# A change to a kernel

A Trainium2 kernel in Tile. Each change is traced through the code before it is run; then its result is given, and at the end why.

## The inputs

From the reference program:

~~~python
D_MODEL = 1024
BATCH = 1
SEQ = 512
DEPTH = 2
DEC_BATCH = 8
DEC_SEQ = 8
PAST_LEN = 512
PAGE_SIZE = 128
N_A = DEPTH // 2
N_B = DEPTH - N_A
N_HEADS = 8
HEAD_DIM = 64
V_DIM = 2 * HEAD_DIM
QK_WIDTH = 2 * N_HEADS * HEAD_DIM
V_WIDTH = N_HEADS * V_DIM
CONV_W = 31
_FF_RAW = -(-8 * D_MODEL // 3)
D_FF = -(-_FF_RAW // 256) * 256
N_BUCKETS = 32
MAX_DISTANCE = 128
Q_BLOCK = 128
EPS = 1e-6
kernel_name = "yoco_conformer_diffattn_decoder_step"
_drawn_inputs = setup_inputs
def setup_inputs(seed: int = 0) -> dict:
    key = jax.random.key(seed)
    ks = iter(jax.random.split(key, 48))
    def nrm(shape, scale):
        return jax.random.normal(next(ks), shape, jnp.float32) * scale
    def gain(shape):
        return 1.0 + nrm(shape, 0.02)
    n_pages = PAST_LEN // PAGE_SIZE
    n_used = DEC_BATCH * n_pages
    n_pool = n_used + max(1, n_used // 4)
    perm = jax.random.permutation(next(ks), n_pool)
    page_table = perm[:n_used].reshape(DEC_BATCH, n_pages).astype(jnp.int32)
    d_in = D_MODEL ** -0.5
    return {
        'x_prompt': nrm((BATCH, SEQ, D_MODEL), 1.0),
        'x_sample': nrm((DEC_BATCH, DEC_SEQ, D_MODEL), 1.0),
        'state_conv': nrm((N_A, DEC_BATCH, CONV_W - 1, D_MODEL), 0.5),
        'cache_k': nrm((n_pool, PAGE_SIZE, N_HEADS, 2, HEAD_DIM), 1.0),
        'cache_v': nrm((n_pool, PAGE_SIZE, N_HEADS, V_DIM), 1.0),
        'page_table': page_table,
        'rel_bias': nrm((N_BUCKETS, N_HEADS), 0.5),
        'conv_norm': gain((N_A, D_MODEL)),
        'w_pw1': nrm((N_A, D_MODEL, 2 * D_MODEL), d_in),
        'b_pw1': nrm((N_A, 2 * D_MODEL), 0.02),
        'w_dw': nrm((N_A, CONV_W, D_MODEL), CONV_W ** -0.5),
        'b_dw': nrm((N_A, D_MODEL), 0.02),
        'conv_mid_norm': gain((N_A, D_MODEL)),
        'w_pw2': nrm((N_A, D_MODEL, D_MODEL), d_in),
        'b_pw2': nrm((N_A, D_MODEL), 0.02),
        'kv_norm': gain((D_MODEL,)),
        'w_kv': nrm((D_MODEL, QK_WIDTH + V_WIDTH), d_in),
        'k_norm': gain((HEAD_DIM,)),
        'attn_norm': gain((N_B, D_MODEL)),
        'w_q': nrm((N_B, D_MODEL, QK_WIDTH), d_in),
        'q_norm': gain((N_B, HEAD_DIM)),
        'lambda_q1': nrm((N_B, HEAD_DIM), 0.1),
        'lambda_k1': nrm((N_B, HEAD_DIM), 0.1),
        'lambda_q2': nrm((N_B, HEAD_DIM), 0.1),
        'lambda_k2': nrm((N_B, HEAD_DIM), 0.1),
        'sub_norm': gain((N_B, V_DIM)),
        'w_o': nrm((N_B, V_WIDTH, D_MODEL), V_WIDTH ** -0.5),
        'ffn_norm': gain((DEPTH, D_MODEL)),
        'w_gate': nrm((DEPTH, D_MODEL, D_FF), d_in),
        'w_up': nrm((DEPTH, D_MODEL, D_FF), d_in),
        'w_down': nrm((DEPTH, D_FF, D_MODEL), D_FF ** -0.5),
    }
def setup_inputs(seed=0):
    import zlib
    import numpy as np
    out = dict(_drawn_inputs(seed))
    spreads = {}
    factors = {'conv_norm': 2.668,
     'conv_mid_norm': 3.064,
     'kv_norm': 2.841,
     'k_norm': 2.86,
     'attn_norm': 5.511,
     'q_norm': 5.643,
     'lambda_q1': 3.891,
     'lambda_k1': 6.571,
     'sub_norm': 6.339,
     'ffn_norm': 3.099}
    for name, (base, spread) in spreads.items():
        noise = np.random.default_rng([zlib.crc32(name.encode()), seed]).standard_normal(out[name].shape)
        drawn = base * np.exp(spread * noise) if base else spread * noise
        out[name] = __import__('jax').numpy.asarray(drawn.astype(out[name].dtype))
    for name, factor in factors.items():
        out[name] = (out[name] * factor).astype(out[name].dtype)
    return out
~~~

## The kernel

This version passes the check below. Parts that the changes do not touch are left out, as marked.

~~~python
import math
import concourse.bass as bass
import concourse.tile as tile
from concourse import mybir
F32 = mybir.dt.float32
F32R = mybir.dt.float32r
I32 = mybir.dt.int32
AF = mybir.ActivationFunctionType
ALU = mybir.AluOpType
AX = mybir.AxisListType
PSUM = bass.MemoryType.PSUM
DRAM = bass.MemoryType.DRAM
D = 1024
KT = 8
TP = 512
TS = 64
T = TP + TS
HN = T // 2
H = 8
CW = 31
NF = 22
FGROUPS = (8, 7, 7)
EPS = 1e-6
LAM_INIT = 0.8 - 0.6 * math.exp(-0.3 * 1)
# ... lines 25 to 30 stand in the diff
    nc = tc.nc
    from contextlib import ExitStack
    ctx = ExitStack()
    with ctx:
        pool = lambda name, bufs=1, **k: ctx.enter_context(tc.tile_pool(name=name, bufs=bufs, **k))
# ... lines 36 to 41 left out
        drp = pool("dr", 1, space=DRAM)
        def ps():
            return psp.tile([128, 512], F32, name="ps")
        def tt():
            return tmp.tile([128, 640], F32, name="t")
        def sm(n=8):
            t = small.tile([128, 16], F32, name="sm")
# ... lines 49 to 59 stand in the diff
        ones = const.tile([128, 128], F32, name="ones")
        nc.vector.memset(ones, 1.0)
        mhalf = const.tile([128, 8], F32, name="mhalf")
        nc.vector.memset(mhalf, -0.5)
        cvec = const.tile([128, 1], F32, name="cvec")
        nlam = const.tile([128, 1], F32, name="nlam")
        gq8 = const.tile([128, 1], F32, name="gq8")
# ... lines 67 to 69 left out
        def col(i):
            return vec[:, i:i + 1]
        def split_w(src, n, gains=None):
            raw = wp.tile([128, 1024], F32, name="raw", bufs=9)
            nc.sync.dma_start(out=raw[:, :n], in_=src)
            hi = wp.tile([128, 1024], F32R, name="whi", bufs=2)
            lo = wp.tile([128, 1024], F32R, name="wlo", bufs=2)
            if gains is None:
                nc.scalar.copy(out=hi[:, :n], in_=raw[:, :n])
                nc.vector.tensor_tensor(out=lo[:, :n], in0=raw[:, :n], in1=hi[:, :n].bitcast(F32),
                                        op=ALU.subtract)
            else:
                w = n // len(gains)
                for i, g in enumerate(gains):
                    s = slice(i * w, (i + 1) * w)
                    nc.scalar.activation(out=hi[:, s], in_=raw[:, s], func=AF.Copy, scale=g)
                    nc.vector.scalar_tensor_tensor(out=lo[:, s], in0=raw[:, s], scalar=g,
                                                   in1=hi[:, s].bitcast(F32), op0=ALU.mult, op1=ALU.subtract)
            return hi, lo
        def mm_tile(whi, wlo, nk, xhi, xlo, k0=0):
            p = (ps(), ps())
            for k in range(nk):
                wh = whi[:, k * 128:(k + 1) * 128]
                wl = wlo[:, k * 128:(k + 1) * 128]
                for w, x, last in ((wh, xhi, 0), (wh, xlo, 0), (wl, xhi, 1)):
                    for hf in range(2):
                        nc.tensor.matmul(p[hf][:, :HN], lhsT=w, rhs=x[:, k, hf * HN:(hf + 1) * HN],
                                         start=(k == 0 and w is wh and x is xhi),
                                         stop=(k == nk - 1 and last == 1))
            return p
        def new_x(pl, suffix=""):
            return (pl.tile([128, KT, T], F32R, name="xhi" + suffix), pl.tile([128, KT, T], F32R, name="xlo" + suffix))
        def split_x(xhi, xlo, k, src, g=None):
            if g is None:
                nc.scalar.copy(out=xhi[:, k, :], in_=src)
                nc.vector.tensor_tensor(out=xlo[:, k, :], in0=src, in1=xhi[:, k, :].bitcast(F32), op=ALU.subtract)
            else:
                nc.scalar.activation(out=xhi[:, k, :], in_=src, func=AF.Copy, scale=g)
                nc.vector.scalar_tensor_tensor(out=xlo[:, k, :], in0=src, scalar=g,
                                               in1=xhi[:, k, :].bitcast(F32), op0=ALU.mult, op1=ALU.subtract)
        class Stats:
# ... lines 111 to 114 left out
            def add(self, src):
                if self.n == 0:
                    nc.scalar.activation(out=self.acc[:, :T], in_=src, func=AF.Square)
                else:
                    sq = tt()
                    nc.scalar.activation(out=sq[:, :T], in_=src, func=AF.Square)
                    nc.gpsimd.tensor_tensor(out=self.acc[:, :T], in0=self.acc[:, :T], in1=sq[:, :T], op=ALU.add)
                self.n += 1
            def tok(self):
                p = ps()
                for b in range(5):
                    nc.tensor.matmul(p[:, b:b + 1], lhsT=self.acc[:, b * 128:(b + 1) * 128], rhs=ones[:, 0:1],
                                     start=True, stop=True)
                ms = sm()
                nc.vector.tensor_scalar(out=ms[:, :5], in0=p[:, :5], scalar1=1.0 / D, scalar2=EPS,
                                        op0=ALU.mult, op1=ALU.add)
# ... lines 131 to 138 stand in the diff
                    in0=ident.rearrange("p (o c) -> p o c", o=1).broadcast_to([128, 5, 128]),
                    in1=r[:, 0:5].rearrange("p (b o) -> p b o", o=1).broadcast_to([128, 5, 128]), op=ALU.mult)
                R = tt()
                for hf in range(2):
                    p = ps()
                    nc.tensor.matmul(p[:, :HN], lhsT=ones, rhs=dg[:, hf * HN:(hf + 1) * HN], start=True, stop=True)
                    nc.scalar.copy(out=R[:, hf * HN:(hf + 1) * HN], in_=p[:, :HN])
                return R
        def mul_R(out, p, R):
            for hf in range(2):
                s = slice(hf * HN, (hf + 1) * HN)
                nc.vector.tensor_tensor(out=out[:, s], in0=p[hf][:, :HN], in1=R[:, s], op=ALU.mult)
        def add_h(out, p, h):
# ... lines 152 to 188 stand in the diff
            mkp = sload("mk_p", [H, 640])
            rel4 = sload("rel4", [128, H])
            ohs = sload("oh_s", [128, 2, 576])
# ... lines 192 to 194 left out
            vrow = sp.tile([H, 640], F32, name="vrow")
            for s, n in ((0, 512), (512, 128)):
# ... lines 197 to 203 stand in the diff
                    nc.vector.tensor_tensor(
                        out=lt[:, hf, :, c, :],
                        in0=rel4.rearrange("p (h o) -> p h o", o=1).broadcast_to([128, H, 8]),
                        in1=dmk[:, hf, :].rearrange("p (o t) -> p o t", o=1).broadcast_to([128, H, 8]), op=ALU.mult)
            p = ps()
            p2 = ps()
# ... lines 210 to 221 left out
            le = sp.tile([128, 2], F32, name="le")
            nc.vector.tensor_reduce(out=le, in_=ld, axis=AX.X, op=ALU.add)
            nc.scalar.activation(out=le, in_=le, func=AF.Exp)
            nc.vector.tensor_scalar(out=nlam, in0=le[:, 1:2], scalar1=le[:, 0:1], scalar2=-LAM_INIT,
                                    op0=ALU.subtract, op1=ALU.add)
            nc.vector.scalar_tensor_tensor(out=cvec, in0=sel[:, 1:2], scalar=nlam, in1=sel[:, 0:1],
# ... lines 228 to 310 stand in the diff
                    for k in range(KT):
                        (nc.vector if k % 3 < 2 else nc.gpsimd).tensor_tensor(
                            out=c[:, k, :], in0=c[:, k, :], in1=R[:, :T], op=ALU.mult)
                        nc.scalar.activation(out=c[:, k, :], in_=c[:, k, :], func=AF.Silu, scale=col(V_MID + k))
                        split_x(shi, slo, k, c[:, k, :])
                    xhi, xlo = new_x(actp)
                    st = Stats()
# ... lines 318 to 327 left out
            def last0(m, p):
                if m == 0:
                    xh2.extend(new_x(actp))
                    st2.append(Stats())
                hn = tt()
# ... lines 333 to 339 stand in the diff
        with tc.tile_pool(name="kvq", bufs=1) as kp:
            kT = kp.tile([128, H, T], F32, name="kT")
            qT = kp.tile([128, H, TP], F32, name="qT")
            vv = kp.tile([128, 5, 1024], F32, name="vv")
# ... lines 344 to 349 stand in the diff
                    hi, lo = split_w(A["w_kvq"][idx, k2], 1024, [col(gain + 2 * k2), col(gain + 2 * k2 + 1)])
                    for kk in range(2):
                        k = 2 * k2 + kk
                        wh, wl = hi[:, kk * 512:(kk + 1) * 512], lo[:, kk * 512:(kk + 1) * 512]
                        for b in range(5):
                            n = 128 if b < 4 else 64
                            bs = slice(b * 128, b * 128 + n)
# ... lines 357 to 364 stand in the diff
                def evac_v(b, n, p):
                    dst = vv[:n, b, hf * 512:(hf + 1) * 512]
                    if b % 2 == 0:
                        nc.scalar.activation(out=dst, in_=p[:n, :], func=AF.Copy, scale=rt[0][:n, b:b + 1])
                    else:
# ... lines 370 to 378 stand in the diff
                nc.scalar.activation(out=sq[:n, :512], in_=raw[:n, :512], func=AF.Square)
                ss = sm()
                nc.vector.tensor_reduce(out=ss[:n], in_=sq[:n, :512].rearrange("p (g d) -> p g d", g=8),
                                        axis=AX.X, op=ALU.add)
                nc.vector.tensor_scalar(out=ss[:n], in0=ss[:n], scalar1=1.0 / 64, scalar2=EPS,
                                        op0=ALU.mult, op1=ALU.add)
                rk = sm()
                nc.gpsimd.tensor_tensor(out=rk[:n], in0=ss[:n], in1=mhalf[:n, :8], op=ALU.pow)
                nc.vector.tensor_tensor(
# ... lines 388 to 412 stand in the diff
                                rows = slice(64 * cc, 64 * cc + 64)
                                o = (h_ % 2) * 16 + cc * 8
                                nc.scalar.activation(
# ... lines 416 to 422 stand in the diff
                    K = []
                    V = []
                    for j in range(4):
                        r = nc.sync.value_load(pt[0:1, 4 * b + j:4 * b + j + 1], min_val=0, max_val=39)
                        kt = wp.tile([128, 1024], F32, name="raw", bufs=9)
                        nc.sync.dma_start(out=kt, in_=A["ck"][bass.ds(r, 1)].rearrange("o p n -> p (o n)"))
                        vt = wp.tile([128, 1024], F32, name="raw", bufs=9)
# ... lines 430 to 433 left out
                    for pg in range(4):
                        for par in range(2):
                            for j in range(4):
                                h_ = 2 * j + par
# ... lines 438 to 440 left out
                    for par in range(2):
                        for j in range(4):
                            h_ = 2 * j + par
# ... lines 444 to 449 left out
                    nc.vector.tensor_tensor_reduce(out=t[:, 512:576], in0=s2[:, :64], in1=nbias[:, b, :], scale=1.0,
                                                   scalar=m[:, 0:1], op0=ALU.add, op1=ALU.max, accum_out=m[:, 1:2])
                    nc.vector.tensor_scalar(out=m[:, 2:3], in0=m[:, 1:2], scalar1=-1.0, scalar2=None, op0=ALU.mult)
                    nc.scalar.activation(out=t[:, :T], in_=t[:, :T], func=AF.Exp, bias=m[:, 2:3],
                                         accum_out=m[:, 3:4])
                    nc.vector.reciprocal(out=m[:, 4:5], in_=m[:, 3:4])
# ... lines 456 to 461 stand in the diff
                        n = 128 if k < 4 else 64
                        nc.tensor.matmul(pav[:n, k, :], lhsT=t[:, k * 128:k * 128 + n], rhs=cs, start=True, stop=True)
# ... lines 464 to 469 stand in the diff
                        for k in range(5):
                            for j in range(4):
                                h_ = 4 * g + j
                                es = slice(h_ * 128, (h_ + 1) * 128)
                                if k < 4:
                                    l, r = aT[:, k, 8 * h_:8 * h_ + 32], V[k][:, es]
# ... lines 476 to 482 left out
                    nc.vector.tensor_reduce(out=ss[:, :2], in_=sq[:, :256].rearrange("p (g e) -> p g e", g=2),
                                            axis=AX.X, op=ALU.add)
                    nc.vector.tensor_scalar(out=ss[:, 2:4], in0=ss[:, 0:2], scalar1=1.0 / 128, scalar2=EPS,
                                            op0=ALU.mult, op1=ALU.add)
                    nc.gpsimd.tensor_tensor(out=ss[:, 4:6], in0=ss[:, 2:4], in1=mhalf[:, :2], op=ALU.pow)
                    on = tt()
# ... lines 489 to 494 stand in the diff
                                            identity=ident)
                    src = pT[:, :256].rearrange("p (h t) -> p h t", h=8)[:, :, 0:8]
                    dst = slice(TP + b, T, 8)
# ... lines 498 to 542 stand in the diff
                    nc.vector.reciprocal(out=r0[:, :4], in_=pr[:, :4])
                    sq = tt()
                    nc.scalar.activation(out=sq[:, :512], in_=po, func=AF.Square)
                    ss = sm()
# ... lines 547 to 550 left out
                    nc.vector.tensor_scalar(out=ss[:, 4:8], in0=ss[:, :4], scalar1=1.0 / 128, scalar2=EPS,
                                            op0=ALU.mult, op1=ALU.add)
                    sc = sm()
                    nc.gpsimd.tensor_tensor(out=sc[:, :4], in0=ss[:, 4:8], in1=mhalf[:, :4], op=ALU.pow)
                    nc.vector.tensor_tensor(out=sc[:, 4:8], in0=sc[:, :4], in1=r0[:, :4], op=ALU.mult)
                    on = tt()
# ... lines 557 to 562 stand in the diff
                                            identity=ident)
# ... lines 564 to 573 stand in the diff
            st = Stats()
            for m in range(KT):
                nc.scalar.dma_start(out=h[:, m, :], in_=hspill[m])
                p = mm_tile(*split_w(A["w_o"][m], 1024), KT, xhi, xlo)
                add_h(h[:, m, :], p, h[:, m, :])
                split_x(yhi, ylo, m, h[:, m, :], col(V_FFN1 + m))
                st.add(h[:, m, :])
# ... lines 581 to 587 stand in the diff
    f = np.float32
    nf = np.maximum(n, 1).astype(f)
    large = 16 + (np.log(nf / f(16)) / f(math.log(128 / 16)) * f(16)).astype(np.int32)
    return np.where(n < 16, n, np.minimum(large, 31))
def _constants():
    import numpy as np
    f = np.float32
    C = {}
# ... lines 596 to 602 left out
    cc = (p // 8) % 2
# ... lines 604 to 626 left out
    C["dmask"] = np.ascontiguousarray(np.tile(np.eye(32, dtype=f), (4, 1)))
    return C
def _layout(i):
# ... lines 630 to 645 left out
    wd = i["w_dw"][0]
# ... lines 647 to 649 left out
    L["w1"] = ca(wtiles(i["w_pw1"][0]).reshape(2, KT, 128, D).transpose(1, 0, 2, 3))
    L["w2"] = wtiles(i["w_pw2"][0])
    L["w_gu"] = ca(np.stack([np.stack([wtiles(i["w_gate"][l]), wtiles(i["w_up"][l])], 1) for l in range(2)], 0))
    L["w_dn"] = ca(np.stack([wtiles(i["w_down"][l]) for l in range(2)], 0))
# ... lines 654 to 665 left out
_OUT = {"yT": (KT, 128, T), "csp": (KT, 128, 30), "css": (KT, 128, 240), "kT": (128, H, T), "vp": (TP, D),
        "vs": (TS, D)}
def kernel(**inputs):
# ... lines 669 to 673 left out
    A = {k: nc.dram_tensor("in_" + k, a.shape, mybir.dt.from_np(a.dtype), kind="ExternalInput").ap()
         for k, a in arrays.items()}
    O = {k: nc.dram_tensor("out_" + k, s, F32, kind="ExternalOutput").ap() for k, s in _OUT.items()}
# ... lines 677 to 691 left out
~~~

## The check

Each version is built for the chip and then run in the instruction-level simulator with its race detector on. The run must end, and the outputs must be finite and agree with the reference within bounds. A version can fail by a data race, a semaphore race, a deadlock, NaN or inf, wrong values, a read of memory that it has not written, or a refusal by the build. The simulator fills memory that was never written with NaN and refuses most reads of bytes that still belong to an earlier tile. Tile gives a tile its slot at its first write; tiles of one tag take their slots in the order in which the code first writes them, while other ready work may be reordered; a deadlock over slots is found when the kernel is built.

## Change 1, to the kernel above

~~~diff
--- before.py
+++ after.py
@@ -25,6 +25,7 @@
 UP = 544
 US = 39 * 8
 PE_TILES = (3, 4, 5, 6, 7)
+NTAP = 13
 V_CONV, V_BPW1, V_BDW, V_MID, V_BPW2, V_KV, V_ATT, V_FFN0, V_FFN1, V_K, V_Q, V_SUB, NVEC = (
     0, 8, 24, 32, 40, 48, 56, 64, 72, 80, 81, 82, 83)
 def build(tc, A, O):
@@ -49,11 +50,11 @@
             return t[:, :n]
         def cload(name, shape, dt=F32):
             t = const.tile(shape, dt, name="c_" + name)
-            nc.scalar.dma_start(out=t, in_=A[name])
+            nc.gpsimd.dma_start(out=t, in_=A[name])
             return t
+        vec = cload("vec", [128, NVEC])
         ident = cload("ident", [128, 128])
         rev = cload("rev", [128, 128])
-        vec = cload("vec", [128, NVEC])
         comb = cload("comb", [128, 88])
         sel = cload("sel", [128, 2])
         pt = cload("pt", [1, 32], I32)
@@ -131,8 +132,9 @@
                 r = const.tile([128, 8], F32, name="rtok", bufs=2)
                 nc.gpsimd.tensor_tensor(out=r[:, :5], in0=ms[:, :5], in1=mhalf[:, :5], op=ALU.pow)
                 return r
-            def bcast(self):
-                r = self.tok()
+            def bcast(self, r=None):
+                if r is None:
+                    r = self.tok()
                 dg = tt()
                 nc.vector.tensor_tensor(
                     out=dg.rearrange("p (b c) -> p b c", b=5),
@@ -152,37 +154,12 @@
             for hf in range(2):
                 s = slice(hf * HN, (hf + 1) * HN)
                 nc.vector.tensor_tensor(out=out[:, s], in0=p[hf][:, :HN], in1=h[:, s], op=ALU.add)
-        def ffn(l, xhi, xlo, st, h, last):
-            R = None
-            f0 = 0
-            with tc.tile_pool(name=f"hid{l}", bufs=1) as hp:
-                for gi, gn in enumerate(FGROUPS):
-                    hhi = hp.tile([128, 8, T], F32R, name="hhi")
-                    hlo = hp.tile([128, 8, T], F32R, name="hlo")
-                    for f in range(gn):
-                        pg = mm_tile(*split_w(A["w_gu"][l, f0 + f, 0], 1024), KT, xhi, xlo)
-                        pu = mm_tile(*split_w(A["w_gu"][l, f0 + f, 1], 1024), KT, xhi, xlo)
-                        if R is None:
-                            R = st.bcast()
-                        g = tt()
-                        mul_R(g, pg, R)
-                        nc.scalar.activation(out=g[:, :T], in_=g[:, :T], func=AF.Silu)
-                        u = tt()
-                        mul_R(u, pu, R)
-                        nc.vector.tensor_tensor(out=u[:, :T], in0=u[:, :T], in1=g[:, :T], op=ALU.mult)
-                        split_x(hhi, hlo, f, u[:, :T])
-                    for m in range(KT):
-                        p = mm_tile(*split_w(A["w_dn"][l, m, :, f0 * 128:(f0 + gn) * 128], gn * 128), gn, hhi, hlo)
-                        if gi < len(FGROUPS) - 1:
-                            add_h(h[:, m, :], p, h[:, m, :])
-                        else:
-                            last(m, p)
-                    f0 += gn
         skew = drp.tile([H, 640], F32, name="skew")
-        with tc.tile_pool(name="setup", bufs=1) as sp:
+        def tables():
+          with tc.tile_pool(name="setup", bufs=1, side="right") as sp:
             def sload(name, shape):
                 t = sp.tile(shape, F32, name="s_" + name)
-                nc.gpsimd.dma_start(out=t, in_=A[name])
+                nc.sync.dma_start(out=t, in_=A[name])
                 return t
             rel = sload("rel", [32, H])
             ohp = sload("oh_p", [32, 640])
@@ -197,7 +174,7 @@
                 p = ps()
                 nc.tensor.matmul(p[:H, :n], lhsT=rel, rhs=ohp[:, s:s + n], start=True, stop=True)
                 nc.vector.tensor_tensor(out=vrow[:, s:s + n], in0=p[:H, :n], in1=mkp[:, s:s + n], op=ALU.add)
-            nc.gpsimd.dma_start(out=skew, in_=vrow)
+            nc.sync.dma_start(out=skew, in_=vrow)
             lt = sp.tile([128, 2, H, 2, 8], F32, name="lt")
             for hf in range(2):
                 for c in range(2):
@@ -228,83 +205,139 @@
                                            op0=ALU.mult, op1=ALU.add)
             nc.vector.tensor_scalar(out=gq8, in0=col(V_Q), scalar1=0.125, scalar2=None, op0=ALU.mult)
             nc.vector.tensor_scalar(out=gsub, in0=col(V_SUB), scalar1=1.0 - LAM_INIT, scalar2=None, op0=ALU.mult)
+        def ffn(l, xhi, xlo, st, h, last):
+            R = None
+            f0 = 0
+            with tc.tile_pool(name=f"hid{l}", bufs=1) as hp:
+                for gi, gn in enumerate(FGROUPS):
+                    hhi = hp.tile([128, 8, T], F32R, name="hhi")
+                    hlo = hp.tile([128, 8, T], F32R, name="hlo")
+                    for f in range(gn):
+                        pg = mm_tile(*split_w(A["w_gu"][l, f0 + f, 0], 1024), KT, xhi, xlo)
+                        if R is None:
+                            r = st.tok()
+                        pu = mm_tile(*split_w(A["w_gu"][l, f0 + f, 1], 1024), KT, xhi, xlo)
+                        if R is None:
+                            R = st.bcast(r)
+                            if l == 0:
+                                tables()
+                        g = tt()
+                        mul_R(g, pg, R)
+                        nc.scalar.activation(out=g[:, :T], in_=g[:, :T], func=AF.Silu)
+                        u = tt()
+                        mul_R(u, pu, R)
+                        nc.vector.tensor_tensor(out=u[:, :T], in0=u[:, :T], in1=g[:, :T], op=ALU.mult)
+                        split_x(hhi, hlo, f, u[:, :T])
+                    for m in range(KT):
+                        p = mm_tile(*split_w(A["w_dn"][l, m, :, f0 * 128:(f0 + gn) * 128], gn * 128), gn, hhi, hlo)
+                        if gi < len(FGROUPS) - 1:
+                            add_h(h[:, m, :], p, h[:, m, :])
+                        else:
+                            last(m, p)
+                    f0 += gn
         hspill = drp.tile([KT, 128, T], F32, name="hspill")
         with tc.tile_pool(name="h0", bufs=1) as hp0:
             h = hp0.tile([128, KT, T], F32, name="h")
             xhi, xlo = new_x(actp)
             st = Stats()
+            w0 = split_w(A["w1"][0, 0], 1024)
             for k in range(KT):
-                (nc.sync if k % 2 == 0 else nc.scalar).dma_start(out=h[:, k, :], in_=A["xT"][k])
+                nc.scalar.dma_start(out=h[:, k, :], in_=A["xT"][k])
+            for k in range(KT):
                 split_x(xhi, xlo, k, h[:, k, :], col(V_CONV + k))
-                st.add(h[:, k, :])
             with tc.tile_pool(name="cv", bufs=1) as cvp:
                 c = cvp.tile([128, KT, T], F32, name="c")
                 smid = Stats()
                 with tc.tile_pool(name="u", bufs=2) as up:
                     wd = up.tile([128, KT, CW], F32, name="wd", bufs=1)
-                    nc.gpsimd.dma_start(out=wd, in_=A["wd"])
+                    nc.sync.dma_start(out=wd, in_=A["wd"])
                     wd4 = up.tile([128, KT, 32], F32, name="wd4", bufs=1)
-                    nc.gpsimd.dma_start(out=wd4, in_=A["wd4"])
+                    nc.sync.dma_start(out=wd4, in_=A["wd4"])
                     dmask = up.tile([128, 32], F32, name="dmask", bufs=1)
-                    nc.gpsimd.dma_start(out=dmask, in_=A["dmask"])
+                    nc.sync.dma_start(out=dmask, in_=A["dmask"])
+                    pend = []
+                    def conv_pe(d, sw, u4):
+                        pa, pb = ps(), ps()
+                        for (pp, off, st_, n) in ((pa, 0, 4, TP), (pb, 540, 32, TS)):
+                            for a in range(8):
+                                for j in range(4):
+                                    nc.tensor.matmul(pp[32 * j:32 * j + 32, :n], lhsT=sw[:, a * 4 + j, :],
+                                                     rhs=u4[:, j, off + st_ * a:off + st_ * a + n],
+                                                     start=(a == 0), stop=(a == 7))
+                        nc.scalar.activation(out=c[:, d, :TP], in_=pa, func=AF.Identity, bias=col(V_BDW + d))
+                        nc.scalar.activation(out=c[:, d, TP:], in_=pb[:, :TS], func=AF.Identity,
+                                             bias=col(V_BDW + d))
+                        smid.add(c[:, d, :])
+                    dve = []
+                    def taps(n):
+                        for _ in range(min(n, len(dve))):
+                            dve.pop(0)()
+                    def tap(d, u, w, o, s, n, st_):
+                        def go():
+                            src = u[:, o + w * st_:o + w * st_ + n]
+                            dst = c[:, d, s:s + n]
+                            if w == 0:
+                                nc.vector.tensor_scalar(out=dst, in0=src, scalar1=wd[:, d, 0:1],
+                                                        scalar2=col(V_BDW + d), op0=ALU.mult, op1=ALU.add)
+                            else:
+                                nc.vector.scalar_tensor_tensor(out=dst, in0=src, scalar=wd[:, d, w:w + 1],
+                                                               in1=dst, op0=ALU.mult, op1=ALU.add)
+                            if w == CW - 1 and s > 0:
+                                smid.add(c[:, d, :])
+                        return go
                     R = None
                     for d in range(KT):
                         u = up.tile([128, UP + US], F32, name="u", bufs=4)
                         nc.gpsimd.memset(u[:, 0:30], 0.0)
                         nc.gpsimd.memset(u[:, 542:544], 0.0)
                         nc.gpsimd.memset(u[:, UP + 304:UP + 312], 0.0)
-                        nc.gpsimd.dma_start(out=u[:, UP:UP + 240], in_=A["state"][d])
-                        pv = mm_tile(*split_w(A["w1"][d, 0], 1024), KT, xhi, xlo)
+                        nc.sync.dma_start(out=u[:, UP:UP + 240], in_=A["state"][d])
+                        pv = mm_tile(*(w0 if d == 0 else split_w(A["w1"][d, 0], 1024)), KT, xhi, xlo)
+                        if d == 0:
+                            for k in range(KT):
+                                st.add(h[:, k, :])
+                        taps(NTAP)
                         pg = mm_tile(*split_w(A["w1"][d, 1], 1024), KT, xhi, xlo)
                         if R is None:
                             R = st.bcast()
-                        with tc.high_priority():
-                            g = tt()
-                            mul_R(g, pg, R)
-                            nc.scalar.activation(out=g[:, :T], in_=g[:, :T], func=AF.Sigmoid, bias=col(V_BPW1 + 8 + d))
-                            v = tt()
-                            mul_R(v, pv, R)
-                            for o, s, n in ((30, 0, TP), (UP + 240, TP, TS)):
-                                nc.vector.scalar_tensor_tensor(
-                                    out=u[:, o:o + n], in0=v[:, s:s + n], scalar=col(V_BPW1 + d), in1=g[:, s:s + n],
-                                    op0=ALU.add, op1=ALU.mult)
-                        nc.gpsimd.dma_start(out=O["csp"][d], in_=u[:, 512:542])
-                        nc.gpsimd.dma_start(out=O["css"][d], in_=u[:, UP + 64:UP + 304])
+                        if len(pend) > 1:
+                            conv_pe(*pend.pop(0))
+                        g = tt()
+                        mul_R(g, pg, R)
+                        nc.scalar.activation(out=g[:, :T], in_=g[:, :T], func=AF.Sigmoid, bias=col(V_BPW1 + 8 + d))
+                        v = tt()
+                        mul_R(v, pv, R)
+                        for o, s, n in ((30, 0, TP), (UP + 240, TP, TS)):
+                            nc.vector.scalar_tensor_tensor(
+                                out=u[:, o:o + n], in0=v[:, s:s + n], scalar=col(V_BPW1 + d), in1=g[:, s:s + n],
+                                op0=ALU.add, op1=ALU.mult)
+                        nc.sync.dma_start(out=O["csp"][d], in_=u[:, 512:542])
+                        nc.sync.dma_start(out=O["css"][d], in_=u[:, UP + 64:UP + 304])
                         if d in PE_TILES:
                             u4 = up.tile([128, 4, 540 + 288], F32, name="u4")
-                            for s in range(4):
-                                for j in range(4):
-                                    nc.gpsimd.dma_start(out=u4[32 * s:32 * s + 32, j, 0:540],
-                                                        in_=u[32 * j:32 * j + 32, s:s + 540])
-                                    nc.gpsimd.dma_start(out=u4[32 * s:32 * s + 32, j, 540:828],
-                                                        in_=u[32 * j:32 * j + 32, UP + 8 * s:UP + 8 * s + 288])
+                            us = drp.tile([128, UP + US], F32, name="us", bufs=3)
+                            nc.sync.dma_start(out=us, in_=u)
+                            for j in range(4):
+                                for dst, o, st_, n in ((0, 0, 1, 540), (540, UP, 8, 288)):
+                                    src = us[32 * j:32 * j + 32, o:o + n]
+                                    nc.sync.dma_start(
+                                        out=u4[:, j, dst:dst + n],
+                                        in_=bass.AP(tensor=src.tensor, offset=src.offset,
+                                                    ap=[[st_, 4], [UP + US, 32], [1, n]]))
                             sw = up.tile([128, 32, 32], F32, name="sw")
                             nc.gpsimd.tensor_tensor(
                                 out=sw, in0=dmask.rearrange("p (o c) -> p o c", o=1).broadcast_to([128, 32, 32]),
                                 in1=wd4[:, d, :].rearrange("p (a o) -> p a o", o=1).broadcast_to([128, 32, 32]),
                                 op=ALU.mult)
-                            pa, pb = ps(), ps()
-                            for (pp, off, st_, n) in ((pa, 0, 4, TP), (pb, 540, 32, TS)):
-                                for a in range(8):
-                                    for j in range(4):
-                                        nc.tensor.matmul(pp[32 * j:32 * j + 32, :n], lhsT=sw[:, a * 4 + j, :],
-                                                         rhs=u4[:, j, off + st_ * a:off + st_ * a + n],
-                                                         start=(a == 0), stop=(a == 7))
-                            nc.scalar.activation(out=c[:, d, :TP], in_=pa, func=AF.Identity, bias=col(V_BDW + d))
-                            nc.scalar.activation(out=c[:, d, TP:], in_=pb[:, :TS], func=AF.Identity,
-                                                 bias=col(V_BDW + d))
+                            pend.append((d, sw, u4))
                         else:
                             for w in range(CW):
                                 for o, s, n, st_ in ((0, 0, TP, 1), (UP, TP, TS, 8)):
-                                    src = u[:, o + w * st_:o + w * st_ + n]
-                                    dst = c[:, d, s:s + n]
-                                    if w == 0:
-                                        nc.vector.tensor_scalar(out=dst, in0=src, scalar1=wd[:, d, 0:1],
-                                                                scalar2=col(V_BDW + d), op0=ALU.mult, op1=ALU.add)
-                                    else:
-                                        nc.vector.scalar_tensor_tensor(out=dst, in0=src, scalar=wd[:, d, w:w + 1],
-                                                                       in1=dst, op0=ALU.mult, op1=ALU.add)
-                        smid.add(c[:, d, :])
+                                    dve.append(tap(d, u, w, o, s, n, st_))
+                        taps(NTAP)
+                    while pend:
+                        conv_pe(*pend.pop(0))
+                    taps(1000)
                 R = smid.bcast()
                 with tc.tile_pool(name="s", bufs=1) as sp2:
                     shi, slo = new_x(sp2, "b")
@@ -333,7 +366,7 @@
                 add_h(hn, p, h[:, m, :])
                 split_x(xh2[0], xh2[1], m, hn[:, :T])
                 st2[0].add(hn[:, :T])
-                nc.gpsimd.dma_start(out=hspill[m], in_=hn[:, :T])
+                nc.sync.dma_start(out=hspill[m], in_=hn[:, :T])
             ffn(0, xhi, xlo, st, h, last0)
         xhi, xlo = xh2
         st = st2[0]
@@ -344,6 +377,7 @@
             qz = kp.tile([128, 8, H, 32], F32, name="qz")
             nc.gpsimd.memset(qz, 0.0)
             rt = [None]
+            late = []
             def proj(idx, gain, evac):
                 P5 = [ps() for _ in range(5)]
                 for k2 in range(4):
@@ -357,8 +391,12 @@
                             nc.tensor.matmul(P5[b][:n, :], lhsT=xhi[:, k, bs], rhs=wh, start=(k == 0), stop=False)
                             nc.tensor.matmul(P5[b][:n, :], lhsT=xhi[:, k, bs], rhs=wl, start=False, stop=False)
                             nc.tensor.matmul(P5[b][:n, :], lhsT=xlo[:, k, bs], rhs=wh, start=False, stop=(k == KT - 1))
-                if rt[0] is None:
-                    rt[0] = st.tok()
+                    if rt[0] is None:
+                        rt[0] = st.tok()
+                    if k2 >= 1:
+                        for _ in range(2):
+                            if late:
+                                late.pop(0)()
                 for b in range(5):
                     evac(b, 128 if b < 4 else 64, P5[b])
             for hf in range(2):
@@ -370,9 +408,9 @@
                         nc.vector.tensor_scalar(out=dst, in0=p[:n, :], scalar1=rt[0][:n, b:b + 1], scalar2=None,
                                                 op0=ALU.mult)
                 proj(2 + hf, V_KV, evac_v)
-            nc.gpsimd.dma_start(out=O["vp"].rearrange("(b p) e -> p b e", p=128), in_=vv[:, 0:4, :])
-            nc.gpsimd.dma_start(out=O["vs"], in_=vv[:64, 4, :])
-            def headnorm(b, n, p, perm):
+            nc.sync.dma_start(out=O["vp"].rearrange("(b p) e -> p b e", p=128), in_=vv[:, 0:4, :])
+            nc.sync.dma_start(out=O["vs"], in_=vv[:64, 4, :])
+            def headnorm(b, n, p, perm, done):
                 raw = tt()
                 nc.scalar.activation(out=raw[:n, :512], in_=p[:n, :], func=AF.Copy, scale=rt[0][:n, b:b + 1])
                 sq = tt()
@@ -388,25 +426,25 @@
                     out=raw[:n, :512].rearrange("p (g d) -> p g d", g=8),
                     in0=raw[:n, :512].rearrange("p (g d) -> p g d", g=8),
                     in1=rk[:n].rearrange("p (g o) -> p g o", o=1).broadcast_to([n, 8, 64]), op=ALU.mult)
-                pT = ps()
-                for i in range(4):
-                    nc.tensor.transpose(out=pT[:, i * 128:i * 128 + n], in_=raw[:n, i * 128:(i + 1) * 128],
-                                        identity=perm[:n, :n])
-                return pT.rearrange("p (i t) -> p i t", i=4)[:, :, :n]
-            for hf in range(2):
-                def evac_k(b, n, p):
-                    pT = headnorm(b, n, p, ident)
-                    nc.scalar.activation(out=kT[:, 4 * hf:4 * hf + 4, b * 128:b * 128 + n], in_=pT, func=AF.Copy,
-                                         scale=col(V_K))
-                proj(hf, V_KV, evac_k)
-            nc.gpsimd.dma_start(out=O["kT"], in_=kT)
-            for hf in range(2):
-                def evac_q(b, n, p):
-                    pT = headnorm(b, n, p, rev if b < 4 else ident)
-                    if b < 4:
-                        nc.scalar.activation(out=qT[:, 4 * hf:4 * hf + 4, b * 128:(b + 1) * 128], in_=pT,
-                                             func=AF.Copy, scale=gq8)
-                    else:
+                def turn():
+                    pT = ps()
+                    for i in range(4):
+                        nc.tensor.transpose(out=pT[:, i * 128:i * 128 + n], in_=raw[:n, i * 128:(i + 1) * 128],
+                                            identity=perm[:n, :n])
+                    done(pT.rearrange("p (i t) -> p i t", i=4)[:, :, :n])
+                late.append(turn)
+            def evac_k(hf):
+                def done(b, n):
+                    return lambda pT: nc.scalar.activation(out=kT[:, 4 * hf:4 * hf + 4, b * 128:b * 128 + n], in_=pT,
+                                                           func=AF.Copy, scale=col(V_K))
+                return lambda b, n, p: headnorm(b, n, p, ident, done(b, n))
+            def evac_q(hf):
+                def done(b):
+                    def go(pT):
+                        if b < 4:
+                            nc.scalar.activation(out=qT[:, 4 * hf:4 * hf + 4, b * 128:(b + 1) * 128], in_=pT,
+                                                 func=AF.Copy, scale=gq8)
+                            return
                         for i in range(4):
                             h_ = 4 * hf + i
                             for cc in range(2):
@@ -416,7 +454,13 @@
                                     out=qz[rows, :, h_, o:o + 8],
                                     in_=pT[rows, i, :].rearrange("p (t b) -> p b t", b=8),
                                     func=AF.Copy, scale=gq8[rows])
-                proj(4 + hf, V_ATT, evac_q)
+                    return go
+                return lambda b, n, p: headnorm(b, n, p, rev if b < 4 else ident, done(b))
+            proj(0, V_KV, evac_k(0))
+            proj(1, V_KV, evac_k(1))
+            proj(4, V_ATT, evac_q(0))
+            nc.sync.dma_start(out=O["kT"], in_=kT)
+            proj(5, V_ATT, evac_q(1))
             xhi, xlo = new_x(actp)
             with tc.tile_pool(name="att", bufs=2) as ap_:
                 def sample(b):
@@ -456,6 +500,8 @@
                     cs = small.tile([128, 88], F32, name="cs", bufs=2)
                     nc.vector.tensor_scalar(out=cs, in0=comb, scalar1=m[:, 4:5], scalar2=cvec,
                                             op0=ALU.mult, op1=ALU.mult)
+                    yield
+                    yield
                     pa = ps()
                     pav = pa[:, :440].rearrange("p (k n) -> p k n", k=5)
                     for k in range(5):
@@ -464,6 +510,7 @@
                     aT = ap_.tile([128, 5, 88], F32, name="aTs")
                     nc.scalar.copy(out=aT[:, 0:4, :], in_=pav[:, 0:4, :])
                     nc.scalar.copy(out=aT[:64, 4, :], in_=pav[:64, 4, :])
+                    yield
                     po = ps()
                     pov = po[:, :256].rearrange("p (g e) -> p g e", g=2)
                     for g in range(2):
@@ -489,6 +536,8 @@
                     nc.vector.tensor_tensor(
                         out=on[:, :256].rearrange("p (g e) -> p g e", g=2), in0=pov,
                         in1=ss[:, 4:6].rearrange("p (g o) -> p g o", o=1).broadcast_to([128, 2, 128]), op=ALU.mult)
+                    yield
+                    yield
                     pT = ps()
                     for g in range(2):
                         nc.tensor.transpose(out=pT[:, g * 128:(g + 1) * 128], in_=on[:, g * 128:(g + 1) * 128],
@@ -498,45 +547,55 @@
                     nc.scalar.activation(out=xhi[:, :, dst], in_=src, func=AF.Copy, scale=gsub)
                     nc.vector.scalar_tensor_tensor(out=xlo[:, :, dst], in0=src, scalar=gsub,
                                                    in1=xhi[:, :, dst].bitcast(F32), op0=ALU.mult, op1=ALU.subtract)
-                def prompt(h_):
+                def head(h_):
                     Tb = ap_.tile([128, 512], F32, name="Tb")
                     base = skew[h_, 0:512]
-                    nc.gpsimd.dma_start(out=Tb, in_=bass.AP(tensor=base.tensor, offset=base.offset,
-                                                            ap=[[1, 128], [1, 512]]))
+                    nc.sync.dma_start(out=Tb, in_=bass.AP(tensor=base.tensor, offset=base.offset,
+                                                          ap=[[1, 128], [1, 512]]))
                     po = ps()
                     s0 = sm()
-                    for i in range(4):
-                        n = 128 * (i + 1)
-                        t = ap_.tile([128, 2, 512], F32, name="pt")
-                        m = sm()
-                        for cc in range(2):
-                            rows = slice(64 * cc, 64 * cc + 64)
-                            S = ps()
-                            nc.tensor.matmul(S[:, :n], lhsT=qT[rows, h_, i * 128:(i + 1) * 128], rhs=kT[rows, h_, :n],
-                                             start=True, stop=True)
-                            nc.vector.tensor_tensor_reduce(out=t[:, cc, :n], in0=S[:, :n], in1=Tb[:, 512 - n:512],
-                                                           scale=-1.0, scalar=3.0e38, op0=ALU.add, op1=ALU.min,
-                                                           accum_out=m[:, cc:cc + 1])
-                            nc.scalar.activation(out=t[:, cc, :n], in_=t[:, cc, :n], func=AF.Exp, scale=-1.0,
-                                                 bias=m[:, cc:cc + 1],
-                                                 accum_out=(s0[:, i:i + 1] if cc == 0 else m[:, 2:3]))
-                        nc.vector.reciprocal(out=m[:, 3:4], in_=m[:, 2:3])
-                        nc.vector.tensor_scalar(out=m[:, 4:5], in0=s0[:, i:i + 1], scalar1=nlam, scalar2=m[:, 3:4],
-                                                op0=ALU.mult, op1=ALU.mult)
-                        a = tt()
-                        nc.vector.scalar_tensor_tensor(out=a[:, :n], in0=t[:, 1, :n], scalar=m[:, 4:5],
-                                                       in1=t[:, 0, :n], op0=ALU.mult, op1=ALU.add)
-                        pT = ps()
-                        for j in range(i + 1):
-                            nc.tensor.transpose(out=pT[:, j * 128:(j + 1) * 128], in_=a[:, j * 128:(j + 1) * 128],
-                                                identity=rev)
-                        aT = ap_.tile([128, 512], F32, name="aT", bufs=3)
-                        nc.scalar.copy(out=aT[:, :n], in_=pT[:, :n])
-                        for j in range(i + 1):
-                            nc.tensor.matmul(po[:, i * 128:(i + 1) * 128], lhsT=aT[:, j * 128:(j + 1) * 128],
-                                             rhs=vv[:, j, h_ * 128:(h_ + 1) * 128], start=(j == 0), stop=(j == i))
-                    return po, s0
-                def prompt_out(h_, po, s0):
+                    done = []
+                    for i in (3, 2, 1, 0):
+                        yield prompt(h_, i, Tb, po, s0, done)
+                    yield sample(h_)
+                    yield prompt_out(h_, po, s0, done)
+                def prompt(h_, i, Tb, po, s0, done):
+                    n = 128 * (i + 1)
+                    t = ap_.tile([128, 2, 512], F32, name="pt", bufs=4)
+                    m = sm()
+                    for cc in range(2):
+                        rows = slice(64 * cc, 64 * cc + 64)
+                        S = ps()
+                        nc.tensor.matmul(S[:, :n], lhsT=qT[rows, h_, i * 128:(i + 1) * 128], rhs=kT[rows, h_, :n],
+                                         start=True, stop=True)
+                        nc.vector.tensor_tensor_reduce(out=t[:, cc, :n], in0=S[:, :n], in1=Tb[:, 512 - n:512],
+                                                       scale=-1.0, scalar=3.0e38, op0=ALU.add, op1=ALU.min,
+                                                       accum_out=m[:, cc:cc + 1])
+                        nc.scalar.activation(out=t[:, cc, :n], in_=t[:, cc, :n], func=AF.Exp, scale=-1.0,
+                                             bias=m[:, cc:cc + 1],
+                                             accum_out=(s0[:, i:i + 1] if cc == 0 else m[:, 2:3]))
+                    nc.vector.reciprocal(out=m[:, 3:4], in_=m[:, 2:3])
+                    nc.vector.tensor_scalar(out=m[:, 4:5], in0=s0[:, i:i + 1], scalar1=nlam, scalar2=m[:, 3:4],
+                                            op0=ALU.mult, op1=ALU.mult)
+                    a = t[:, 0, :]
+                    nc.vector.scalar_tensor_tensor(out=a[:, :n], in0=t[:, 1, :n], scalar=m[:, 4:5],
+                                                   in1=t[:, 0, :n], op0=ALU.mult, op1=ALU.add)
+                    yield
+                    yield
+                    pT = ps()
+                    for j in range(i + 1):
+                        nc.tensor.transpose(out=pT[:, j * 128:(j + 1) * 128], in_=a[:, j * 128:(j + 1) * 128],
+                                            identity=rev)
+                    aT = ap_.tile([128, 512], F32, name="aT", bufs=3)
+                    nc.scalar.copy(out=aT[:, :n], in_=pT[:, :n])
+                    yield
+                    for j in range(i + 1):
+                        nc.tensor.matmul(po[:, i * 128:(i + 1) * 128], lhsT=aT[:, j * 128:(j + 1) * 128],
+                                         rhs=vv[:, j, h_ * 128:(h_ + 1) * 128], start=(j == 0), stop=(j == i))
+                    done.append(i)
+                def prompt_out(h_, po, s0, done):
+                    while len(done) < 4:
+                        yield
                     pr = ps()
                     nc.tensor.matmul(pr[:, :4], lhsT=rev, rhs=s0[:, :4], start=True, stop=True)
                     r0 = sm()
@@ -557,6 +616,8 @@
                     nc.vector.tensor_tensor(
                         out=on[:, :512].rearrange("p (i e) -> p i e", i=4), in0=po.rearrange("p (i e) -> p i e", i=4),
                         in1=sc[:, 4:8].rearrange("p (i o) -> p i o", o=1).broadcast_to([128, 4, 128]), op=ALU.mult)
+                    yield
+                    yield
                     pT = ps()
                     for i in range(4):
                         nc.tensor.transpose(out=pT[:, i * 128:(i + 1) * 128], in_=on[:, i * 128:(i + 1) * 128],
@@ -564,10 +625,24 @@
                     nc.scalar.activation(out=xhi[:, h_, :TP], in_=pT, func=AF.Copy, scale=gsub)
                     nc.vector.scalar_tensor_tensor(out=xlo[:, h_, :TP], in0=pT, scalar=gsub,
                                                    in1=xhi[:, h_, :TP].bitcast(F32), op0=ALU.mult, op1=ALU.subtract)
-                for i in range(8):
-                    po, s0 = prompt(i)
-                    sample(i)
-                    prompt_out(i, po, s0)
+                units = (u for h_ in range(8) for u in head(h_))
+                live = []
+                step = 0
+                more = True
+                while more or live:
+                    for g in list(live):
+                        if next(g, g) is g:
+                            live.remove(g)
+                    if more and len(live) < 6:
+                        g = next(units, None)
+                        if g is None:
+                            more = False
+                        else:
+                            next(g)
+                            live.append(g)
+                    for _ in range(2):
+                        if late:
+                            late.pop(0)()
         with tc.tile_pool(name="h2", bufs=1) as hp2:
             h = hp2.tile([128, KT, T], F32, name="h2")
             yhi, ylo = new_x(hp2, "c")
@@ -581,7 +656,7 @@
             def last1(m, p):
                 y = tt()
                 add_h(y, p, h[:, m, :])
-                nc.gpsimd.dma_start(out=O["yT"][m], in_=y[:, :T])
+                nc.sync.dma_start(out=O["yT"][m], in_=y[:, :T])
             ffn(1, yhi, ylo, st, h, last1)
 def _buckets(n):
     import numpy as np
~~~

### Trace

1. Diff order.
 a) `NTAP = 13`; constant loads move to the gpsimd queue, `vec` first.
 b) `bcast(r=None)` accepts an earlier `tok` result.
 c) The setup block becomes `tables()`, pool `side="right"`, called inside `ffn(0)`; its DMAs go to sync.
 d) `ffn` splits `tok` from `bcast`.
 e) Input loads go to scalar; `st.add` follows the first `pv`.
 Conv: DVE taps queue in `dve`, PE tiles in `pend`; `u4` is filled through DRAM tile `us` (`bufs=3`).
 g) Projections: transposes are deferred through `late`, `tok` moves inside the loop, order is 0, 1, 4, 5.
 h) Attention becomes generators; `pt` has 4 slots, `a` aliases `t[:, 0, :]`, i runs 3, 2, 1, 0.
 i) Output DMAs move to sync.

2. Constants. The first `col(V_CONV + k)` use follows `vec`'s load in code, and the load is a tracked write. `pt` arrives by gpsimd DMA before sync's `value_load`; Tile supplies that wait.

3. `tables()`. Do consumers come after it? `nlam`, `cvec`, `gq8` are `const` tiles of `build`, written in `tables()` during the first trip of `ffn(0)`. Their readers (`evac_q`, `sample`, `prompt`) come later. `skew` is allocated outside. The creation of `gsub` and `nbias` falls in left-out lines, so their scope cannot be seen. PSUM at the call: `pg` and `pu` hold four tiles, the `bcast` tiles are consumed, and printed lines add `p` and `p2`, giving six. The count in lines 210-221 is not shown.
 Space: `setup` shows roughly 14 KiB. By then `cv` and `u` are closed, and those exceeded `hid0` plus this amount.

4. `ffn`: on f = 0, `r = st.tok()` precedes `st.bcast(r)`; later trips have R set and skip both. `rtok` has two slots and the values are consumed promptly.

5. Conv taps. Each DVE tile queues 31 x 2 = 62 closures. `tap` binds d, u, w, o, s, n, st_ as arguments, so late execution sees the right values. Cumulative taps at the end of d = 0, 1, 2, 3, 4: 13, 39, 65, 91, 117.
 Does `u` with four slots block? At d = 4 the fifth `u` needs a slot; tile 0 ended at tap 62, before 91. At d = 5, tile 1 ends at 124 while 117 are traced. However, `u` of d = 3 has only the csp, css and `us` DMAs as readers, all traced earlier, so its slot frees. Even if tile 1's slot were the one required, taps 118 to 124 run on vector and need nothing from the sixth `u`. No cycle.
 End: 182 taps by d = 7, and `taps(1000)` flushes to 186.

6. Statistics. `smid.add` comes at `w == CW - 1 and s > 0`, after the prompt segment's last tap of that d. That gives 3 calls plus 5 from `conv_pe`, total 8, before `smid.bcast()`. The first one, tap 62, initialises `acc`. `st.add` runs at d = 0 before `st.bcast()`.

7. `pend`. d = 3 and d = 4 append. At d = 5 `len(pend) > 1` pops 3 before the third `u4` and `sw` are written; d = 6 pops 4, d = 7 pops 5, the tail pops 6 and 7. Two slots suffice. PSUM: pv 2 + pg 2 + pa, pb = 6.

8. `us` DMA. Is all of `u` written? Columns 0:30 memset, 30:542 computed, 542:544 memset, then 544 + 0:240 state, 240:304 computed, 304:312 memset: the full 856. Source `ap=[[st_, 4], [UP + US, 32], [1, n]]`: destination partition 32s + r reads row 32j + r at column o + s*st_, exactly the old sixteen-block mapping. Largest columns: 3 + 539 = 542, and 24 + 287 = 311 within 312. No overrun.
 The stepping dims are on the DRAM side; the SBUF side is `u4[:, j, ...]` with partitions in dim 0, the blocking that the Trainium skill's DMA page recommends. The shapes are [128, n] against [4, 32, n], equal in elements and order; the Trainium skill does not say whether the builder demands equal ranks. That stays a doubt. The tensor handle is `us`'s own, as with `skew`, so the write-then-read dependency attaches to it.

9. Projections. `proj(0)` appends five turns. `proj(1)` pops two at each of k2 = 1, 2, 3, six allowed, so all five go. The same holds in 4 and 5. Thus kT is complete when its output DMA is traced after `proj(4)`, and qT heads 0 to 3 are done in `proj(5)`. PSUM: P5 is 5 plus one or two `pT`.
 Temporaries: five `raw` plus one `sq` is six. The count of `tmp` slots is left out; with fewer, `sq` waits for a turn that does not depend on it, so no cycle shows. Closures bind hf, b, n, raw per call.

10. Attention start. After `proj(5)` five turns remain; steps 1 to 3 pop 2, 2, 1, and the qz turn (b = 4) is last, at step 3. `sample(0)` is the fifth unit, step 5, so qz is full. Heads 4 to 7 of qT are read much later.

11. Generator slots. A prompt started at step s transposes at s + 2 and does its PV matmuls at s + 3. Live generators advance before a new one starts, so about two `pt` tiles are live against 4, and aT needs at most 3. `sample` holds V from s to s + 3; eight `raw` tiles against 9, and the next sample is at least six steps later. Persistent PSUM across steps: `po` of one or two heads; all other PSUM tiles are consumed in their own segment. `prompt_out` spins on `len(done) < 4`; prompt i = 0 sits earlier in `live`, so it finishes.

12. `po` accumulation. A `start=True` clears the written-bits of the whole bank in its quadrants. Each group's j loop sits in one segment, so groups do not interleave: i = 3 finishes all four matmuls before i = 2 starts. Data of finished groups stays.

13. `a = t[:, 0, :]`: output equals `in1` element for element on vector, SBUF, fp32, two tensor inputs; no shifted overlap. Legal and correct.

14. Space in attention: kvq 63,488, act 36,864, wp 53,248, att (pt 16,384, Tb 4,096, aT 6,144, aTs 3,520) 30,144: 183,744. The unchanged second-FFN stage holds 36,864 + 18,432 + 36,864 + 36,864 + 53,248 = 182,272. Growth of the peak is 1,472 bytes; the remaining pools are not shown, so the exact total cannot be formed.

15. Weighing. No certain fault was found. Residual doubts: the rank mismatch in the `u4` DMA, `tmp` and `small` slot counts, the slim growth in space. The riskiest new access is the `us` read, closed by `ap=[[st_, 4], [UP + US, 32], [1, n]]` staying inside the fully written 856 columns. The forecast is a pass.

Verdict before the run: it passes the check (chance of passing: 77 in 100).

### Result

The version passed the check.

## Why change 1 passed

A near version read memory that it had not written, or went out of bounds:

~~~text
RuntimeError: Attempt to read data for psum tensor ps_7786 (id: 254) accessed memory that's potentially conflicting with
  - ps_7790 (line 45, 
~~~

From that version to this one:

~~~diff
--- before.py
+++ after.py
@@ -555,9 +555,10 @@
                     po = ps()
                     s0 = sm()
+                    done = []
                     for i in (3, 2, 1, 0):
-                        yield prompt(h_, i, Tb, po, s0)
+                        yield prompt(h_, i, Tb, po, s0, done)
                     yield sample(h_)
-                    yield prompt_out(h_, po, s0)
-                def prompt(h_, i, Tb, po, s0):
+                    yield prompt_out(h_, po, s0, done)
+                def prompt(h_, i, Tb, po, s0, done):
                     n = 128 * (i + 1)
                     t = ap_.tile([128, 2, 512], F32, name="pt", bufs=4)
@@ -592,5 +593,8 @@
                         nc.tensor.matmul(po[:, i * 128:(i + 1) * 128], lhsT=aT[:, j * 128:(j + 1) * 128],
                                          rhs=vv[:, j, h_ * 128:(h_ + 1) * 128], start=(j == 0), stop=(j == i))
-                def prompt_out(h_, po, s0):
+                    done.append(i)
+                def prompt_out(h_, po, s0, done):
+                    while len(done) < 4:
+                        yield
                     pr = ps()
                     nc.tensor.matmul(pr[:, :4], lhsT=rev, rhs=s0[:, :4], start=True, stop=True)
~~~

The risk is `prompt_out` reading `po` before all four prompt generators have written their columns. Head 0 starts prompts 3, 2, 1, 0 at steps 1 to 4, the sample at 5 and `prompt_out` at 6. A prompt issues its PV matmuls three steps after its start, so `po` is complete only at step 7; at step 6 columns 0:128, those of i = 0, are unwritten.

`while len(done) < 4: yield` holds `prompt_out` at step 6 with three entries in `done`. At step 7 prompt 0, earlier in `live`, appends the fourth, and `prompt_out` goes on in that step. Tile makes a read of a tile wait for the writes to it that the code issues earlier, so the Square over `po` then follows every matmul.

The near version lacks exactly this. Its `prompt_out` ran at step 6 and read the whole of `po` over a quarter not yet written. The simulator refused a read of `ps_7786`, likely `po`, as conflicting with `ps_7790`; the message does not say which tiles these are. The rule that decides comes from the check: a version can fail by a read of memory that it has not written, and the simulator refuses most reads of bytes that still belong to an earlier tile. That the pass would repeat on a chip is not run.

The trace in hindsight. The forecast was right. Step 11 decided it, with `len(done) < 4` and prompt 0 "earlier in `live`", but it asked only whether the wait ends, not what it protects; the riskiest access was named elsewhere. Two false details. Step 5: "182 taps by d = 7, and `taps(1000)` flushes to 186": 182 stand after d = 7's first `taps(NTAP)`; the one at that trip's end takes the last 4, so `taps(1000)` finds nothing. Step 11: "`po` of one or two heads": one, as head 0's is written at steps 4 to 7 and head 1's first at step 10. The pass settles the rank doubt on the `u4` DMA, the `tmp` and `small` slot counts and the space; steps 3, 9 and 14 rested partly on left-out lines.

To carry over. When a straight sequence is cut into generators that advance in steps, work out the step at which each writer of a shared PSUM tile issues, and check that the reader's first segment is held until the last of them.
